# A change to a kernel

A Trainium2 kernel in raw Bass. Each change is traced through the code before it is run; then its result is given, and at the end why.

## The inputs

From the reference program:

~~~python
D_MODEL = 2048
BATCH = 1
SEQ = 256
DEPTH = 1
CHUNK = 64
H_A = 8
DK_A = 128
DV_A = 128
D_A = H_A * DK_A
H_B = 8
DH_B = 128
D_B = H_B * DH_B
N_PAST_CHUNKS = 8
BAND = N_PAST_CHUNKS + 1
REL_FUTURE = CHUNK - 1
REL_PAST = 2 * CHUNK - 1
N_REL = REL_FUTURE + REL_PAST + 1
D_FF = -(-8 * D_MODEL // (3 * 256)) * 256
N_IN = 4 * D_A + 3 * D_B + 2 * D_MODEL
EPS = 1e-6
HEAD_DIM = 128
MIX_WIDTH = D_MODEL
NSA_HEADS = MIX_WIDTH // 2 // HEAD_DIM
NSA_KV_GROUPS = 2
NSA_HPG = NSA_HEADS // NSA_KV_GROUPS
MOBA_HEADS = MIX_WIDTH // 2 // HEAD_DIM
CMP_LEN = 32
CMP_STRIDE = 16
CMP_HIDDEN = HEAD_DIM
SEL_LEN = 64
SEL_TOPK = 16
WINDOW = 512
MOBA_BLOCK = 256
MOBA_TOPK = 3
D_FF_2 = 4 * D_MODEL
ROPE_THETA = 10000.0
NSA_Q_CHUNK = 64
MOBA_Q_CHUNK = 16
NSA_Q_W = NSA_HEADS * HEAD_DIM
NSA_KV_W = NSA_KV_GROUPS * HEAD_DIM
NSA_GATE_W = 3 * NSA_HEADS
MOBA_W = MOBA_HEADS * HEAD_DIM
IN_WIDTHS = (NSA_Q_W,) + (NSA_KV_W,) * 6 + (NSA_GATE_W, MOBA_W, MOBA_W, MOBA_W)
def setup_inputs(seed=0):
    out = dict(first_inputs(seed))
    for name, value in second_inputs(seed + 1).items():
        if name != "x":
            out[name + "_2"] = value
    return out
def setup_inputs(seed=0):
    import zlib
    import numpy as np
    out = dict(_drawn_inputs(seed))
    spreads = {}
    factors = {'b_gate': 8.0,
     'norm_mix': 5.456,
     'norm_ffn': 15.317,
     'hgrn_lb_logits': 2.867,
     'hgrn_out_gain': 7.875,
     'q_gain': 8.0,
     'k_gain': 8.0,
     'rel_bias': 22.733,
     'b_ada_2': 12.529,
     'pre_norm_mix_2': 47.143,
     'post_norm_mix_2': 200.0,
     'cmp_k_pos_2': 64.0,
     'cmp_v_pos_2': 165.602,
     'pre_norm_ffn_2': 200.0,
     'post_norm_ffn_2': 200.0,
     'cmp_k_w1_2': 4.017,
     'cmp_k_w2_2': 4.114,
     'cmp_v_w1_2': 3.511,
     'cmp_v_w2_2': 2.873}
    for name, (base, spread) in spreads.items():
        noise = np.random.default_rng([zlib.crc32(name.encode()), seed]).standard_normal(out[name].shape)
        drawn = base * np.exp(spread * noise) if base else spread * noise
        out[name] = __import__('jax').numpy.asarray(drawn.astype(out[name].dtype))
    for name, factor in factors.items():
        out[name] = (out[name] * factor).astype(out[name].dtype)
    return out
~~~

## The kernel

This version passes the check below. Parts that the changes do not touch are left out, as marked.

~~~python
from contextlib import ExitStack
import numpy as np
import concourse.bass as bass
from concourse import mybir
F32 = mybir.dt.float32
F32R = mybir.dt.float32r
U8 = mybir.dt.uint8
ACT = mybir.ActivationFunctionType
ALU = mybir.AluOpType
AX = mybir.AxisListType
ds = bass.ds
P = 128
# ... lines 13 to 36 left out
GT = GCOL // P
# ... lines 38 to 126 left out
def build(nc, A, out, scratch):
    with ExitStack() as ctx:
# ... lines 129 to 131 left out
        def S(name):
            if name not in sems:
                sems[name] = ctx.enter_context(nc.semaphore(name))
            return sems[name]
# ... lines 136 to 203 left out
        def by_tile(ap, t, heads=slice(0, H)):
            v = ap.rearrange("p (t h s) -> p t h s", t=TT, h=H)[:, t, heads]
# ... lines 206 to 221 left out
        def head_block(dst, src, b):
            f, a = b // 4, b % 4
            o = dst[32 * f:32 * f + 32].rearrange("p (k s c) -> p k s c", s=4, c=32)[:, :, a]
            return o, bank(src, a, f).rearrange("p (k c) -> p k c", c=32)
# ... lines 226 to 261 left out
        heads = [b[:, i * 1024:(i + 1) * 1024] for b in (qm, km) for i in range(2)]
        head_banked = [blk(9)[:, i % 2 * 1024:(i % 2 + 1) * 1024] for i in range(4)]
# ... lines 264 to 402 left out
            group("w_in_2", DA, 8)
            pl.phase("qn")
            group("w_in_2", 0, 8)
            group("w_in_2", GCOL, 8)
            for u in range(8):
                load(wv["w_in_2"][:, u * KU:(u + 1) * KU, DA + GCOL:DA + 2 * GCOL])
                w = wv["cmp_v_w1_2" if u // 4 else "cmp_k_w1_2"]
                load(w[:, (u % 4) * 8:(u % 4 + 1) * 8, :], shape=8)
            group("w_in_2", DA + 2 * GCOL, 8)
            pl.phase("moba")
            with sp.Fori(0, 3) as i:
                pl.enter(i, 24, 0, 0, 1)
                for j in range(2):
                    for u in range(8):
                        c0 = DA + 3 * GCOL + N_GATE + j * GCOL
                        load(wv["w_in_2"][:, u * KU:(u + 1) * KU, ds(i * 2 * GCOL + c0, GCOL)])
            pl.leave(3, 24, 0, 0, 1)
            pl.ada = ()
            looped("w_o_2", 0, 4, 4)
            pl.phase("wo")
            for g in range(4):
                group("w_o_2", g * GCOL, 4, k0=8)
            def up(i):
                for j in range(2):
                    for u in range(8):
                        load(wv["w_up_2"][:, u * KU:(u + 1) * KU, ds(i * 2 * GCOL + j * GCOL, GCOL)])
            def down(i):
                for g in range(4):
                    for u in range(4):
                        load(wv["w_down_2"][:, ds(i * 8 + u * KU, KU), g * GCOL:(g + 1) * GCOL])
            pl.phase("ffn2_first")
            up(0)
            pl.phase("ffn2")
            up(1)
            down(0)
            with sp.Fori(0, 3) as i:
                pl.enter(i, 72, 0, 0, 1)
                for r in range(2):
                    pl.phase("ffn2")
                    up(i * 2 + (r + 2))
                    down(i * 2 + (r + 1))
            pl.leave(3, 72, 0, 0, 1)
            down(7)
            for t in range(TT):
                for c in range(4):
                    sp.wait_ge(S("x_done"), 4 * t + c + 1)
                    sp.dma_start(out[t * P:(t + 1) * P, c * GCOL:(c + 1) * GCOL], cols(X, c)[:, t]).then_inc(S("stored"), 16)
            sp.wait_ge(S("stored"), 128)
        @block.gpsimd
        def _(pool):
            def gate_bias(n):
                src = bass.AP(A["b_gate"].tensor, n * GCOL, [[0, P], [1, GCOL]])
                pool.dma_start(brow[n], src).then_inc(S(f"bias_in{n % 2}"), 16)
            pool.memset(ST, 0.0).then_inc(S("zeroed"), 1)
            pool.wait_ge(S("x_lo"), 8)
            pool.dma_start(lmaskf, A["lmask"]).then_inc(S("mask_in"), 16)
            pool.dma_start(ext[:, P:P + N_REL], A["rel_rev"]).then_inc(S("ext_in"), 16)
            pool.wait_ge(S("ext_full"), 2)
            pool.dma_start(scratch, ext).then_inc(S("ext_out"), 16)
            pool.wait_ge(S("ext_out"), 16)
            pool.wait_ge(S("c_done"), N_PAIRED)
            gate_bias(0)
            gate_bias(1)
            pool.wait_ge(S("o_mm"), 1)
            for n in (2, 3):
                pool.wait_ge(S("gate_lin"), n - 1)
                gate_bias(n)
            pool.wait_ge(S("hn_in"), 1)
            src = bass.AP(scratch.tensor, 0, [[1, P], [EXT, H], [1, T]])
            pool.dma_start(tiles(HK), src).then_inc(S("hk_in"), 16)
            for n in range(4, 8):
                pool.wait_ge(S("gate_lin"), n - 1)
                gate_bias(n)
            pool.wait_ge(S("att_s"), N_B)
            pool.dma_start(blk(10)[:, 1152:1664], A["rope"]).then_inc(S("rope_in"), 16)
            pool.wait_ge(S("gate_lin"), 8)
            pool.dma_start(X, A["x"].rearrange("(t p) n -> p t n", p=P)).then_inc(S("x_again"), 16)
            pool.wait_ge(S("merged"), 4)
            pool.dma_start(wg, wv["w_in_2"][:, :, DA + 3 * GCOL:DA + 3 * GCOL + N_GATE]).then_inc(S("wg_in"), 16)
            pool.dma_start(w2[:, 0], A["cmp_k_w2_2"]).then_inc(S("wg_in"), 16)
# ... lines 483 to 488 stand in the diff
                pool.wait_ge(S("row_out"), 16 * (n + 1))
# ... lines 490 to 495 stand in the diff
            row(0)
            pool.wait_ge(S("h_mod_lo"), 16)
            pool.memset(blk(0, 2), 0.0).then_inc(S("zeroed"), 1)
            pool.wait_ge(S("row_in"), 16)
            row(1)
        @block.scalar
        def _(act):
            pl = Place()
            def hi():
                s, v = pl.u % NRAW, pl.v % NSPLIT
                act.wait_ge(landed[s], 16 * (pl.u // NRAW + 1) + pl.ou * (16 // NRAW))
                if pl.v >= NSPLIT:
                    act.wait_ge(S("w_used"), pl.v + pl.ov - NSPLIT + 1)
                act.activation(whi[:, v], raw[:, s], ACT.Copy).then_inc(S("w_hi"), 1)
                pl.u += 1
                pl.v += 1
                if pl.follows():
                    pl.past()
            def group(units=8, hooks={}, begin=0):
                for u in range(begin, units):
                    hi()
                    if u in hooks:
                        hooks[u]()
                pl.g += 1
            def full(g, v):
                act.wait_ge(S("w_used"), v)
                return acc[:, g % 2]
            def root_table():
                act.activation(unused, epsc, ACT.Sqrt)
            SQUARED = {1: 0, 2: 4, 3: 8, 5: 11}
            def token_square(k, c, src, tiles=TT):
                at = SQUARED[k] + c
                if at > 1:
                    act.wait_ge(S("nm_sq"), at - 1)
                for t in range(tiles):
                    ins = act.activation(junk[:, c % 2, t], cols(src, c)[:, t], ACT.Square, accum_out=ssq[:, c, t:t + 1])
                ins.then_inc(S("nm_sq"), 1)
            def root(k):
                act.wait_ge(S("nm_tot"), k)
                act.activation(rs[:, k], tot, ACT.Sqrt, bias=epsc, scale=1.0 / D).then_inc(S("nm_root"), 1)
            def norm_hi(k, c, h32):
                act.wait_ge(S("h_ready"), 4 * (k - 1) + c + 1)
                act.activation(hH[:, 4 * c:4 * c + 4], h32[:, 4 * c:4 * c + 4], ACT.Copy).then_inc(S("h_hi"), 1)
            def modulated(index, shift):
                for u in range(8):
                    if u in (4, 6):
                        hi()
                    for j in (2 * u, 2 * u + 1):
                        act.wait_ge(S("h_mod"), 16 * (index - 2) + j + 1)
                        act.activation(hH[:, j], h32[:, j], ACT.Identity, bias=mod[:, shift + j:shift + j + 1])\
                           .then_inc(S("h_mod_hi"), 1)
            act.wait_ge(S("lb_step"), 1)
            act.activation(lb[:, 0:2], lb[:, 0:2], ACT.Exp).then_inc(S("lb_exp"), 1)
            for u in range(8):
                act.wait_ge(S(f"x_in{u}"), 16)
                for j in (2 * u, 2 * u + 1):
                    ins = act.activation(hH[:, j], x0[:, j], ACT.Identity, scale=V("norm_mix", 1, j))
                ins.then_inc(S("x_hi"), 1)
                hi()
            pl.g += 1
            def first_square(t):
                def run():
                    act.wait_ge(S(f"x_rows{t}"), 16)
                    act.activation(blk(6 + t), xn0[:, t], ACT.Square, accum_out=tot[:, t:t + 1]).then_inc(S("x_sq"), 1)
                return run
            def first_root():
                act.wait_ge(S("tables_in"), 16)
                act.wait_ge(S("x_sq"), TT)
                act.activation(rs[:, 0], tot, ACT.Sqrt, bias=epsc, scale=1.0 / D).then_inc(S("nm_root"), 1)
            def first_sigmoid():
                act.wait_ge(S("c_in"), 16)
                act.activation(blk(7), crow[:], ACT.Sigmoid).then_inc(S("c_sig"), 1)
            def evac_sig(g, v, dst, sem):
                def run():
                    if g == 0:
                        act.wait_ge(S("rs0_in"), 1)
                    a = tokens(full(g, v))
                    for t in range(TT):
                        ins = act.activation(dst[:, t], a[:, t], ACT.Sigmoid, scale=rs[:, 0, t:t + 1])
                    ins.then_inc(S(sem), 1)
                return run
            def evac_copy(g, v, dst, sem, scaled=True):
                def run():
                    a = tokens(full(g, v))
                    if scaled:
                        for t in range(TT):
                            ins = act.activation(dst[:, t], a[:, t], ACT.Identity, scale=rs[:, 0, t:t + 1])
                    else:
                        ins = act.activation(dst, a, ACT.Copy)
                    ins.then_inc(S(sem), 1)
                return run
            def q_copy(i):
                def run():
                    act.wait_ge(S("fq_turn"), 2 + i + 1)
                    src = acc[:, i].rearrange("p (h t s) -> p t h s", h=GT, t=TT)
                    for t in range(TT):
                        ins = act.activation(by_tile(qa, t, slice(GT * i, GT * (i + 1))), src[:, t], ACT.Copy)
                    ins.then_inc(S("q_in"), 1)
# ... lines 594 to 599 left out
                def run():
                    act.wait_ge(S("c_diff"), l)
                    k, q = dec[:, 0:TH], dec[:, TH:2 * TH]
                    src = q if l < N_PAIRED else Cb[:, TH:2 * TH]
                    act.activation(k, k, ACT.Exp, scale=-1.0)
                    act.activation(q, src, ACT.Exp).then_inc(S("c_exp"), 1)
                return run
            def values_copy():
                act.wait_ge(S("i_mm"), 1)
                act.activation(iav[:, 1], Wf[:, 1024:2048], ACT.Copy).then_inc(S("i_in"), 1)
# ... lines 610 to 614 left out
            def keys_copy():
                act.wait_ge(S("f_in"), 2)
                for t in range(TT):
                    ins = act.activation(even(kdiv, t), even(ka, t), ACT.Copy)
                ins.then_inc(S("first_level"), 1)
            def queries_copy():
                act.wait_ge(S("q_in"), 2)
                for t in range(TT):
                    ins = act.activation(even(qmul, t), even(qa, t), ACT.Copy)
# ... lines 624 to 646 left out
            def off_copy():
                act.wait_ge(S("lvl"), N_PAIRED + 1)
                act.activation(reversed_last(off.rearrange("p (h s) -> p h s", h=H)), Wf[:, 0:TH].rearrange("p (h s) -> p h s", h=H), ACT.Copy)\
                   .then_inc(S("off_in"), 1)
            def head_square(k):
                def run():
                    src = (ob, qb, kb)[k]
                    if k == 0:
                        act.wait_ge(S("o_mm"), 1)
                        act.wait_ge(S("ext_out"), 16)
                        act.activation(ob, Wf, ACT.Copy).then_inc(S("o_in"), 1)
                        act.wait_ge(S("o_in"), 1)
                    else:
                        act.wait_ge(S("hn_sum"), k)
                        act.wait_ge(S("qk_in"), 4)
                    act.activation(Cb, src, ACT.Square).then_inc(S("hn_sq"), 1)
                return run
            def head_root(k):
                def run():
                    act.wait_ge(S("hn_sum"), k + 1)
                    act.activation(rr[:, 0], rr[:, 2], ACT.Sqrt, bias=epsc, scale=1.0 / P).then_inc(S("hn_root"), 1)
# ... lines 668 to 674 left out
                def run():
                    x, g = ((qb, q_scale), (kb, V("k_gain")))[k - 1]
                    act.wait_ge(S("hn_turn"), k + 1)
                    act.activation(backward(x) if k == 1 else x.rearrange("p (j t) -> p j t", t=P),
                                   Wf.rearrange("p (j t) -> p j t", t=P), ACT.Identity, scale=g).then_inc(S("hn_done"), 1)
                return run
            def gate_sig(n, dst):
                def run():
                    act.wait_ge(S("gate_lin"), n + 1)
                    x = cols(dst, n % 4)
                    act.activation(x, x, ACT.Sigmoid).then_inc(S("gate_in"), 1)
# ... lines 686 to 692 left out
            def att(n, n0, n1):
                if n0 <= n - 3 < n1 and jobs[n - 3][7]:
# ... lines 695 to 697 left out
                    act.activation(backward(y) if kind == "bias" else y.rearrange("p (j t) -> p j t", t=P), src, ACT.Copy)\
                       .then_inc(S("att_y"), 1)
                    if n - 3 in pair_of:
# ... lines 701 to 706 left out
                        act.activation(pair_dst(p, (yH, yH, hH)), pair_src(p), ACT.Copy).then_inc(S("pair_hi"), 1)
                if n0 <= n - 2 < n1:
# ... lines 709 to 713 left out
                    act.activation(pt2[:, m % 2, 0:width], W[:, 2, 0:width], ACT.Copy).then_inc(S("att_pt"), 1)
# ... lines 715 to 735 left out
            def merged_hi(c):
                act.wait_ge(S("w_used"), PHASES["proj_b"][0])
                act.wait_ge(S("m_turn"), c + 1)
                act.activation(hH[:, 4 * c:4 * c + 4], tiles(turned), ACT.Copy).then_inc(S("m_hi"), 1)
# ... lines 740 to 758 left out
                def run():
                    act.wait_ge(S("x1"), c + 1)
                    token_square(1, c, X)
                return run
            def evac_x1(c):
                def run():
                    act.wait_ge(S("h_turn"), c + 1)
                    if c == 0:
                        act.wait_ge(S("m_lo"), 4)
                    for m in range(4):
                        j = 4 * c + m
                        ins = act.activation(mT[:, j], turned[:, m * T:(m + 1) * T], ACT.Identity,
                                             scale=V("norm_ffn", 1, j))
                    ins.then_inc(S("h_ready"), 1)
                return run
            def hi_x1(c):
                def run():
                    act.wait_ge(S("w_used"), PHASES["out"][0] + 24 + 2 * c + 2)
                    norm_hi(1, c, mT)
# ... lines 778 to 800 left out
            def product_hi(q):
                act.activation(in_banks(yH[:, q]), by_bank(gated_turned), ACT.Copy).then_inc(S("ff_hi"), 1)
            def shift(i, n):
                for b in range(i, i + n):
                    ins = act.activation(bank(gated_turned, b % 4, b // 4), bank(banked, b // 4, b % 4), ACT.Copy)
# ... lines 806 to 828 left out
                    hi()
                if down:
                    for _ in range(8):
                        hi()
                pl.g += 6 if down else 2
            ffn1(4, False, 0)
            with act.Fori(0, 10) as i:
                pl.enter(i, 32, 24, 6, 1)
                ffn1(0, True, i + 1)
            pl.leave(10, 32, 24, 6, 1)
            act.wait_ge(S("ff_bank"), 11)
            shift(0, 16)
            act.wait_ge(S("ff_moved"), 11)
            product_hi(slice(GT, 2 * GT))
            for _ in range(8):
                hi()
            pl.g += 4
            root_table()
            for c, ahead in enumerate((0, 2, 1, 1)):
                for _ in range(ahead):
                    hi()
                act.wait_ge(S("ff_sum"), 40 + c + 1)
                token_square(2, c, X, TT if c < 3 else 1)
            root(2)
            modulated(2, 0)
            act.wait_ge(S("wg_in"), 48)
            act.activation(wgh, wg, ACT.Copy).then_inc(S("wg_hi"), 1)
            def values(g, v, dst):
                def run():
                    act.wait_ge(S("w_used"), v)
                    act.activation(dst, tokens(acc[:, g % 2])[:, :, T:], ACT.Copy).then_inc(S("kv_in"), 1)
                return run
            def headed(e, g, dst, width=1024):
                def run():
                    act.wait_ge(S("rope_turn"), e + 1)
                    act.activation(dst, acc[:, g % 2, 0:width], ACT.Copy).then_inc(S("headed"), 1)
                return run
            v2, gg = PHASES["cmp_kv"][0], PHASES["cmp_kv"][1]
            group(begin=6)
            pl.phase("qn")
            def row_copy(n):
                def run():
                    act.wait_ge(S("row_mm"), n + 1)
                    act.activation(rowT, W[0:KT, 2, 0:P], ACT.Copy).then_inc(S("row_sb"), 1)
                return run
            group(hooks={3: values(gg, v2 + 8, roped[0][:, :, T:]), 6: headed(0, gg, blk(0, 0.5)), 7: row_copy(0)})
            def x_hi(kind):
                def run():
                    act.wait_ge(S("cx"), kind + 1)
                    src = cx[:, kind * 1024:kind * 1024 + 960].rearrange("p (l c) -> p l c", c=30)
                    act.activation(cxp[kind][:, :, 0], src, ACT.Copy).then_inc(S("cx_hi"), 1)
                return run
            def also(*fs):
                return lambda: [f() for f in fs]
            group(hooks={5: x_hi(0), 6: also(headed(1, gg + 1, qn[:, 0:1024]), x_hi(1))})
            def hid_sig():
                act.wait_ge(S("hid_sum"), 1)
                act.activation(hsg, hidS, ACT.Sigmoid).then_inc(S("hid_sig"), 1)
            def gates_rows():
                act.wait_ge(S("gates_mm"), 1)
                act.activation(gateT, W[0:2 * N_GATE, 2, 0:T], ACT.Copy).then_inc(S("gates_rows"), 1)
            def gates_copy():
                act.wait_ge(S("gates_turn"), 1)
                act.activation(gates[:].rearrange("p t n -> p (t n)"), W[:, 2, 0:TT * N_GATE], ACT.Sigmoid)\
                   .then_inc(S("gates_in"), 1)
            def kvc_copy():
                act.wait_ge(S("cmp_kv"), 1)
                act.activation(kcT.rearrange("p g c -> p (g c)"), W[:, 0, 0:2 * P], ACT.Copy)
                act.activation(vcm.rearrange("p g c -> p (g c)"), W[:, 0, 2 * P:4 * P], ACT.Copy)\
                   .then_inc(S("kvc_in"), 1)
            for u in range(8):
                hi()
                hi()
                if u == 4:
                    headed(2, gg + 2, qn[:, 1024:2048])()
                if u == 3:
                    gates_rows()
                if u == 7:
                    gates_copy()
            pl.g += 1
# ... lines 909 to 924 stand in the diff
                hooks = {}
                for u in ((4, 7) if j == 0 else (0, 2, 4, 6)):
                    hooks[u] = slot(n, N_B, N_N)
                    n += 1
                end = v2 + 48 + 8 * j
                if j == 0:
# ... lines 931 to 940 stand in the diff
                att(n, N_B, N_N)
                n += 1
            evac_copy(gg + 10, v2 + 96, halfv(vmv, 1), "vm_in", False)()
            att(n, N_B, N_N)
            assert n == N_N + 2
            pl.g += 1
            n = N_N
            gw, vw = PHASES["wo"][1], PHASES["wo"][0]
            def wo_copy(i):
                return evac_copy(gw + i, vw + 4 * (i + 1), cols(O, i), "wo_in", False)
            for i in range(1, 4):
                group(4, hooks={1: slot(n, N_N, N_M), 2: slot(n + 1, N_N, N_M),
                                3: also(wo_copy(i - 1), slot(n + 2, N_N, N_M))})
                n += 3
            pl.phase("wo")
            hi()
            hi()
            att(n, N_N, N_M)
            hi()
            hi()
            wo_copy(3)()
            att(n + 1, N_N, N_M)
            assert n + 1 == N_M + 2
            pl.g += 1
            def square_o(c):
                def run():
                    act.wait_ge(S("o_sum"), c + 1)
                    token_square(3, c, O)
                return run
            group(4)
            group(4, hooks={1: square_o(0)})
            group(4, hooks={1: square_o(1)})
            pl.phase("ffn2_first")
            square_o(2)()
            root_table()
            def half_square(t):
                act.wait_ge(S("o_half"), t + 1)
                act.activation(junk[:, 1, t], cols(O, 3)[:, t], ACT.Square, accum_out=ssq[:, 3, t:t + 1])\
                   .then_inc(S("half_sq"), 1)
            def half_root(k, t, n):
                act.wait_ge(S("half_tot"), n)
                act.activation(rs[:, k, t:t + 1], tot[:, t:t + 1], ACT.Sqrt, bias=epsc, scale=1.0 / D)\
                   .then_inc(S("half_root"), 1)
            def mixed_squares(t):
                for c in range(4):
                    act.wait_ge(S("x_mix"), 4 * t + c + 1)
                    if c >= 2:
                        act.wait_ge(S("mix_sq"), 4 * t + c - 1)
                    act.activation(junk[:, c % 2, t], cols(X, c)[:, t], ACT.Square, accum_out=ssq[:, c, t:t + 1])\
                       .then_inc(S("mix_sq"), 1)
            act.wait_ge(S("nm_sq"), 10)
            half_square(0)
            half_root(3, 0, 1)
            hi()
            mixed_squares(0)
            half_square(1)
            half_root(4, 0, 2)
            half_root(3, 1, 3)
            hi()
            mixed_squares(1)
            half_root(4, 1, 4)
            hi()
            modulated(3, 48)
            def turned_hi(n, h, dst):
                act.wait_ge(S("f2_turn"), 2 * n - 1 + h)
                act.activation(dst[:, 4 * h:4 * h + 4], tiles(act_turned[h]), ACT.Copy).then_inc(S("f2_hi"), 1)
            def first_part(n, h):
                act.activation(gtmp, UP[h], ACT.Relu).then_inc(S("f2_relu"), 1)
            def up(begin, n, prev):
                for u in range(begin, 4):
                    hi()
                if prev:
                    act.wait_ge(S("w_used"), pl.v + pl.ov - 4)
                    turned_hi(n, 0, yH)
                behind = 3 if prev and not begin else 8 - max(4, begin)
                if prev and begin:
                    behind = 7
                for _ in range(behind):
                    hi()
                if prev:
# ... lines 1021 to 1079 left out
        def _(pe):
# ... lines 1081 to 1083 left out
            def group(units, xh, xl, free, k0=0, ready=None, mid=None, hooks={}, a=None, tile=None):
# ... lines 1085 to 1087 left out
                for u in range(units):
# ... lines 1089 to 1091 left out
                    def products(x, w, start, stop):
                        for k in range(KU):
# ... lines 1094 to 1096 left out
                            first = start and u == 0 and k == 0
                            last = stop and u == units - 1 and k == KU - 1
                            wt = w[:, v, k * GCOL:(k + 1) * GCOL]
                            for t in range(TT):
                                ins = mm(a[:, t * GCOL:(t + 1) * GCOL], x[:, kt, t * P:(t + 1) * P], wt, first, last)
# ... lines 1102 to 1116 left out
            def halved_group(units, xh, xl, free, ready=None, a=None):
# ... lines 1118 to 1120 left out
                for t in range(TT):
                    for u in range(units):
                        v = (pl.v + u) % NSPLIT
                        def products(x, w, start, stop):
                            for k in range(KU):
                                kt = u * KU + k
                                first = start and u == 0 and k == 0
                                last = stop and u == units - 1 and k == KU - 1
                                ins = mm(a[:, t * GCOL:(t + 1) * GCOL], x[:, kt, t * P:(t + 1) * P],
                                         w[:, v, k * GCOL:(k + 1) * GCOL], first, last)
# ... lines 1131 to 1144 left out
                def run(u):
                    if u % 2 == 0:
                        pe.wait_ge(S(part), 4 * (index - 1) + u // 2 + 1)
# ... lines 1148 to 1154 left out
                def run():
                    pe.wait_ge(S("row_cols"), n + 1)
                    pe.transpose(W[0:KT, 2, 0:P], modA[:, a], ident).then_inc(S("row_mm"), 1)
# ... lines 1158 to 1163 left out
                    def run():
                        pe.wait_ge(S(summed[0]), summed[1][c])
                        if c >= 2:
                            pe.wait_ge(S("h_mod"), 16 * (index - 2) + 4 * (c - 2) + 4)
                        turn(cols(X, c), odd if c % 2 else turned, "h_turn")
# ... lines 1169 to 1181 left out
                def run(u):
                    pe.wait_ge(S("h_mod_lo"), 8 * (index - 2) + u + 1)
                return run
            def mod_tile(index):
                def run(kt):
                    pe.wait_ge(S("h_mod_hi"), 16 * (index - 2) + kt + 1)
# ... lines 1188 to 1224 left out
                def run():
                    pe.wait_ge(S("sig_f" if e < 2 else "q_silu"), e % 2 + 1)
                    for m in range(GT):
                        for t in range(TT):
                            ins = pe.transpose(acc[:, e % 2, m * T + t * P:m * T + (t + 1) * P],
                                               fq[e % 2][:, t, m * P:(m + 1) * P], ident)
                    ins.then_inc(S("fq_turn"), 1)
                return run
            def head_turn(k):
                def run():
                    pe.wait_ge(S("hn_in"), k + 1)
                    if k == 1:
                        pe.wait_ge(S("y_lo"), 1)
                    if k == 2:
                        pe.wait_ge(S("hn_done"), 1)
                    x = tokens((ob, qb, kb)[k])
                    for h in range(H):
                        for t in range(TT):
                            ins = pe.transpose(Wf[:, h * T + t * P:h * T + (t + 1) * P], x[:, t, h * P:(h + 1) * P], ident)
                    ins.then_inc(S("hn_turn"), 1)
                return run
            def att(n, n0, n1):
# ... lines 1247 to 1274 left out
                if n0 <= n < n1:
# ... lines 1276 to 1278 left out
                    elif n >= N_N:
                        pe.wait_ge(S("rope_moved"), 4)
# ... lines 1281 to 1294 left out
            def also(*fs):
                return lambda: [f() for f in fs]
# ... lines 1297 to 1326 left out
            def pair_ready(first):
                def run(u):
                    pe.wait_ge(S("pair_lo"), first + u + 1)
# ... lines 1330 to 1338 left out
                def run():
                    pe.wait_ge(S("merged"), c + 1)
                    if c:
                        pe.wait_ge(S("m_lo"), c)
                    turn(cols(M, c), turned, "m_turn")
# ... lines 1344 to 1381 left out
            def rope_turn(e, g, heads=GT):
                def run():
                    pe.wait_ge(S("roped"), e + 1)
                    for m in range(heads):
                        for t in range(TT):
                            ins = pe.transpose(acc[:, g % 2, m * T + t * P:m * T + (t + 1) * P],
                                               roped[e][:, t, m * P:(m + 1) * P], ident)
                    ins.then_inc(S("rope_turn"), 1)
# ... lines 1390 to 1437 left out
            hooks = {u: also(cmp_unit(u // 4, u % 4), also_sel.get(u, lambda: None)) for u in range(8)}
# ... lines 1439 to 1444 left out
            for j in range(6):
# ... lines 1446 to 1449 left out
                if j == 5:
# ... lines 1451 to 1454 left out
                    hooks[7] = also(hooks[7], slot(n, N_B, N_N))
# ... lines 1456 to 1474 left out
            def down2(n, free, hooks={}, last=False):
                pe.wait_ge(S("f2_lo"), 2 * n)
                for g in range(3 if last else 4):
                    group(4, hH if last else yH, hL if last else yL, free[g], hooks=hooks.get(g, {}), a=DOWN[g])
                if last:
                    halved_group(4, hH, hL, free[3], a=DOWN[3])
            def ffn2(n):
                pl.phase("ffn2")
                first, second = ("f2_sum", 4 * n - 5) if n > 1 else ("f2_relu", 1), ("f2_sum", 4 * n - 4) if n > 1 else ("f2_relu", 2)
                group(8, hH, hL, (first,), a=UP[0])
# ... lines 1485 to 1495 left out
        def _(dve):
# ... lines 1497 to 1634 left out
            def forget(i):
                def run():
                    dve.wait_ge(S("fq_turn"), i + 1)
                    f = Cb.rearrange("p (t h s) -> p t h s", t=TT, h=H)
                    heads = slice(GT * i, GT * (i + 1))
# ... lines 1640 to 1644 left out
                    for t in range(TT):
                        dve.tensor_scalar(by_tile(ka, t, heads), f[:, t, heads], -1.0, 1.0, ALU.mult, ALU.add)
                    for t in range(TT):
                        c = f[:, t, heads]
# ... lines 1649 to 1662 left out
                def run():
                    dve.wait_ge(S(signal), i + 1)
                    for t in range(TT):
                        ins = dve.scalar_tensor_tensor(out=dst[:, t], in0=tokens(acc[:, g % 2])[:, t],
                                                       scalar=rs[:, 0, t:t + 1], in1=dst[:, t],
                                                       op0=ALU.mult, op1=ALU.mult)
                    ins.then_inc(S(done), 1)
# ... lines 1670 to 1711 left out
                def run():
                    take(l - 1)
                    diff(l)
                return run
            def decayed(l):
                def run():
                    dve.wait_ge(S("c_exp"), l + 1)
                    k, q = dec[:, 0:TH], dec[:, TH:2 * TH]
                    if l < N_PAIRED:
                        b = 1 << l
                        k, q = packed(k, b), packed(q, b)
                        dve.tensor_tensor(k, k, earlier(ka, b), ALU.mult)
                        dve.tensor_tensor(q, q, later(qa, b), ALU.mult).then_inc(S("c_done"), 1)
                    else:
                        dve.tensor_tensor(k, k, ka[:, 0:TH], ALU.mult)
                        dve.tensor_tensor(q, q, qa[:, TH:2 * TH], ALU.mult).then_inc(S("c_done"), 1)
                return run
            def also(*fs):
                return lambda: [f() for f in fs]
# ... lines 1731 to 1745 left out
                def run():
                    dve.wait_ge(S("hn_sq"), k + 1)
                    if k:
                        dve.wait_ge(S("hn_root"), k)
                    dve.tensor_reduce(rr[:, 2], Cb.rearrange("p (j d) -> p j d", d=P), AX.X, ALU.add)\
                       .then_inc(S("hn_sum"), 1)
                return run
            def head_apply(k):
                def run():
                    dve.wait_ge(S("hn_root"), k + 1)
                    then(dve.reciprocal(rr[:, 1], rr[:, 0]))
                    x = (ob, qb, kb)[k].rearrange("p (j d) -> p j d", d=P)
                    if k == 0:
                        then(dve.tensor_tensor(ob, ob, ga, ALU.mult))
                    dve.tensor_tensor(x, x, rr[:, 1].unsqueeze(2).to_broadcast([P, 2 * H, P]), ALU.mult)\
                       .then_inc(S("hn_in"), 1)
# ... lines 1762 to 1769 left out
                def run():
                    g = PHASES["gate_a"][1] + n if n < 4 else PHASES["gate_b"][1] + n - 4
                    v = PHASES["gate_a"][0] + 8 * (n + 1) if n < 4 else PHASES["gate_b"][0] + 8 * (n - 3)
                    dve.wait_ge(S("w_used"), v)
                    dve.wait_ge(S(f"bias_in{n % 2}"), 16 * (n // 2 + 1))
                    if n == 0:
                        dve.wait_ge(S("c_done"), N_PAIRED)
                    for t in range(TT):
                        ins = dve.scalar_tensor_tensor(out=cols(dst, n % 4)[:, t], in0=tokens(acc[:, g % 2])[:, t],
                                                       scalar=rs[:, 0, t:t + 1], in1=brow[n],
                                                       op0=ALU.mult, op1=ALU.add)
                    ins.then_inc(S("gate_lin"), 1)
# ... lines 1782 to 1827 left out
                def run():
                    m = cols(M, i)
                    dve.wait_ge(S("gate_in"), i + 1)
                    dve.wait_ge(S("w_used"), PHASES["proj_a"][0] + 4 * (i + 1))
                    dve.tensor_tensor(m, m, tokens(acc[:, (PHASES["proj_a"][1] + i) % 2]), ALU.mult).then_inc(S("pa_in"), 1)
                return run
            def by_gate_b(i):
                def run():
                    g, m = cols(sgb, i), cols(M, i)
                    dve.wait_ge(S("gate_in"), i + 5)
                    dve.wait_ge(S("w_used"), PHASES["proj_b"][0] + 4 * (i + 1))
                    dve.tensor_tensor(g, g, tokens(acc[:, (PHASES["proj_b"][1] + i) % 2]), ALU.mult).then_inc(S("pb_in"), 1)
                    dve.wait_ge(S("pb_in"), i + 1)
                    dve.wait_ge(S("pa_in"), i + 1)
                    dve.tensor_tensor(m, m, g, ALU.add).then_inc(S("merged"), 1)
# ... lines 1843 to 1860 left out
                def run():
                    if i == 0:
                        dve.wait_ge(S("x_again"), 16)
                    dve.wait_ge(S("w_used"), PHASES["out"][0] + 8 * (i + 1))
                    x = cols(X, i)
                    dve.tensor_tensor(x, x, tokens(acc[:, (PHASES["out"][1] + i) % 2]), ALU.add).then_inc(S("x1"), 1)
# ... lines 1867 to 1973 left out
            def rotated(e, g, v, heads=GT):
                def run():
# ... lines 1976 to 1980 left out
                    h = lambda x: x[:, :, 0:heads * P].rearrange("p t (h d) -> p t h d", d=P)
                    if e == 0:
                        dve.wait_ge(S("rope_in"), 16)
                    tab = lambda name: tokens(rope[name]).unsqueeze(2).to_broadcast([P, TT, heads, P])
# ... lines 1985 to 1991 left out
            def head_turns(i):
                def run():
                    if i >= 2:
                        dve.wait_ge(S("rope_moved"), i - 1)
                    bank_turn(blk(7)[:, 0:1024], head_banked[i], ("roped", 5 + i + 1), "rope_bank")
                return run
            def blocks(kind):
                def run():
                    dve.wait_ge(S("headed"), 1)
                    base = arena[:, 0:1]
                    src = bass.AP(base.tensor, base.offset + kind * 2 * T,
                                  [list(base.ap[0]), [1, CMP_LEN], [T, 2], [CMP_STRIDE, N_CMP]])
                    pos = V("v_pos" if kind else "k_pos", CMP_LEN)
                    pos = bass.AP(pos.tensor, pos.offset, [list(pos.ap[0]), [1, CMP_LEN], [0, 2], [0, N_CMP]])
                    o = cx[:, kind * 1024:kind * 1024 + 960].rearrange("p (l g c) -> p l g c", g=2, c=N_CMP)
                    dve.tensor_tensor(o, src, pos, ALU.add).then_inc(S("cx"), 1)
                return run
            def blocks_low(kind):
                def run():
                    src = cx[:, kind * 1024:kind * 1024 + 960].rearrange("p (l c) -> p l c", c=30)
                    dve.wait_ge(S("cx_hi"), kind + 1)
                    dve.tensor_tensor(cxp[kind][:, :, 1], src, cxp[kind][:, :, 0].bitcast(F32), ALU.subtract)\
                       .then_inc(S("cx_lo"), 1)
# ... lines 2015 to 2037 left out
            group(hooks={3: also(hidden_rows, rotated(3, gg + 3, v2 + 39, 2)), 5: hidden})
            pl.phase("moba")
            n = N_B
            for j in range(6):
# ... lines 2042 to 2045 left out
                if j == 0:
                    hooks[3] = also(rotated(4, gg + 4, v2 + 48, 2), hooks[3])
                elif j <= 4:
                    hooks[4] = also(rotated(4 + j, gg + 4 + j, v2 + 48 + 8 * j), head_turns(j - 1))
# ... lines 2050 to 2067 left out
                def run():
                    dve.wait_ge(S("wo_in"), i + 1)
                    dve.wait_ge(S("w_used"), PHASES["wo"][0] + 16 + 4 * (i + 1))
                    o = cols(O, i)
                    dve.tensor_tensor(o, o, tokens(acc[:, (PHASES["wo"][1] + i) % 2]), ALU.add).then_inc(S("o_sum"), 1)
                return run
            def by_row(c, summed, rows):
                def run():
                    dve.wait_ge(S(summed[0]), summed[1] + c + 1)
                    dve.wait_ge(S("row_in"), 16 * rows)
                    r = rowB[:, c * GCOL:(c + 1) * GCOL].unsqueeze(1).to_broadcast([P, TT, GCOL])
                    dve.tensor_tensor(cols(OB, c), cols(O, c), r, ALU.mult).then_inc(S("by_row"), 1)
# ... lines 2080 to 2263 left out
~~~

## The check

Each version is built for the chip and then run in the instruction-level simulator with its race detector on. The run must end, and the outputs must be finite and agree with the reference within bounds. A version can fail by a data race, a semaphore race, a deadlock, NaN or inf, wrong values, a read of memory that it has not written, or a refusal by the build. The simulator fills memory that was never written with NaN and refuses most reads of bytes that still belong to an earlier tile.

## Change 1, to the kernel above

~~~diff
--- before.py
+++ after.py
@@ -483,6 +483,12 @@
             pool.dma_start(w2[:, 1], A["cmp_v_w2_2"]).then_inc(S("wg_in"), 16)
             pool.wait_ge(S("h_mod_lo"), 8)
             pool.memset(hid.rearrange("p k g c -> p (k g c)"), 0.0).then_inc(S("zeroed"), 1)
+            def head_moves():
+                for i in range(4):
+                    pool.wait_ge(S("rope_bank"), i + 1)
+                    for b in range(16):
+                        ins = pool.tensor_copy(*head_block(heads[i], head_banked[i], b))
+                    ins.then_inc(S("rope_moved"), 1)
             def row(n):
                 pool.wait_ge(S("row_sb"), n + 1)
                 pool.dma_start(bass.AP(scratch.tensor, 0, [[P, KT], [1, P]]), rowT).then_inc(S("row_out"), 16)
@@ -490,6 +496,7 @@
                 if n:
                     pool.wait_ge(S("by_row"), 5)
                 else:
+                    head_moves()
                     pool.wait_ge(S("att_pv"), N_M)
                 pool.dma_start(rowB, bass.AP(scratch.tensor, 0, [[0, P], [1, D]])).then_inc(S("row_in"), 16)
             pool.wait_ge(S("hk_in"), 16)
@@ -909,16 +916,6 @@
             group(hooks={3: values(gg + 3, v2 + 39, vsel), 4: hid_sig, 6: headed(3, gg + 3, arena[:, 1024:1536], GCOL),
                          7: kvc_copy})
             pl.phase("moba")
-            def head_shift(i, first, count):
-                def run():
-                    if first == 0:
-                        act.wait_ge(S("rope_bank"), i + 1)
-                    for b in range(first, first + count):
-                        o, x = head_block(heads[i], head_banked[i], b)
-                        ins = act.activation(o, x, ACT.Copy)
-                    if first + count == 16:
-                        ins.then_inc(S("rope_moved"), 1)
-                return run
             act.wait_ge(S("row_out"), 16)
             n = N_B
             for j in range(6):
@@ -931,10 +928,8 @@
                     hooks[3] = values(gg + 4, end, vwin)
                     hooks[5] = headed(4, gg + 4, arena[:, 1536:2048], GCOL)
                 elif j == 5:
+                    act.wait_ge(S("rope_bank"), 4)
                     hooks[3] = evac_copy(gg + 9, end, halfv(vmv, 0), "vm_in", False)
-                if j >= 2:
-                    for u in range(8):
-                        hooks[u] = also(head_shift(j - 2, 2 * u, 2), hooks.get(u, lambda: None))
                 group(hooks=hooks)
             for u in range(4):
                 hi()
~~~

### Trace

1. The diff, in order.
 - Pool block, first hunk: defines `head_moves()`. It makes four rounds of a `rope_bank` wait and 16 `pool.tensor_copy` calls from `head_banked[i]` (in `blk(9)`) to `heads[i]` (halves of `qm` and `km`), with one `rope_moved` increment per round.
 - Pool block, second hunk: calls `head_moves()` inside `row(0)`, after the `row_out` wait and before `att_pv` reaches N_M.
 - ACT block, third hunk: removes `head_shift`, which held the same copies, the wait `rope_bank >= i + 1` and the `rope_moved` increment.
 - ACT block, fourth hunk: adds `act.wait_ge(S("rope_bank"), 4)` at j == 5 and drops the attachment of shifts to the hooks at j = 2..5.
 - No PSUM, semaphore name or allocation is added.

2. Counts. Old: j = 2, 3, 4, 5 gave i = 0..3. At each j, u = 0..7 covered b = 0,1 up to 14,15, and the increment stood at `first + count == 16`. New: i = 0..3, b = 0..15, with the increment on the copy of b = 15. Both make 64 copies with the same (dst, src, b). `rope_moved` ends at 4, with increments from one engine only. The waits `rope_moved >= i - 1` on DVE and `rope_moved >= 4` on PE keep their meaning. No second incrementer remains, because the ACT definition is gone, so no wait can be met by a different increment.

3. Operands. `head_banked` is `blk(9)[:, i % 2 * 1024:(i % 2 + 1) * 1024]`, and the destinations are `dst[32 * f:32 * f + 32]`. The destinations `qm`, `km` serve the old ACT copies and are viewed as `[32, k, 32]` for each a. All PSUM seen in these blocks is named `acc`, `W` or `Wf`, while `blk` is the target of Pool DMAs and a Pool memset, so it is SBUF. Could a Pool operand be in PSUM, which GpSimd cannot touch? `qm` and `km` are declared in left-out lines. The MoBA heads are stored to be read by PE, which reads only SBUF, so they are in SBUF too.

4. Partitions. Output starts are 0, 32, 64 or 96, on dim 0. The input is `bank(src, a, f)`; its definition is left out, but its a index differs from f, so the copy may move between 32-partition groups. The Trainium skill, on the GPSIMD engine, describes ordinary elementwise work as split over cores of 16 partitions each and warns of a Pool instruction that reads partitions another core wrote in the preceding Pool instruction. Does that warning bite? The source `blk(9)` is written by DVE in `bank_turn`, not by Pool, and each round waits on `rope_bank` first. No Pool copy reads what another Pool copy wrote. The page does not say whether input and output may start in different groups for this copy; the printed lines hold no refusal.

5. Completion. The increment is on the 16th copy alone. Does it cover the other 15? By the skill an instruction completes when all eight cores are done, and a core starts instruction N+1 only when it has finished its share of N; idle cores send a dummy. So the completion of b = 15 follows every core's earlier shares.

6. Reuse of `head_banked`. DVE `head_turns(0)` writes half 0 with `rope_bank` 1; `head_turns(1)` writes half 1 with 2. `head_turns(2)` waits `rope_moved >= 1`, meaning round 0 on Pool has read half 0, and then overwrites it. `head_turns(3)` waits `rope_moved >= 2`. Pool round 2 waits `rope_bank >= 3`, round 3 waits 4. Both directions stay closed across the engine change, since they were semaphores between two engines before.

7. Readers of `heads`. PE waits `pe.wait_ge(S("rope_moved"), 4)` under `elif n >= N_N`. That covers all 64 writes. No later read of `qm` or `km` by ACT is printed.

8. Deadlock. Pool in `row(0)`: `row_sb >= 1` comes from `row_copy(0)` on ACT, in the group after `pl.phase("qn")`, before "moba". `row_out` reaches 16, which releases ACT's `act.wait_ge(S("row_out"), 16)`; the DMA is issued before `head_moves()`, so that wait is not trapped. Pool then waits `rope_bank` 1..4, given by DVE at j = 1..4, where `hooks[4]` holds `head_turns(j - 1)`. At j = 3, DVE needs `rope_moved` 1, which needs only `rope_bank` 1. At j = 4 it needs 2, which needs 2. ACT at j = 5 needs `rope_bank` 4, which needs no ACT instruction from that j or later in the printed lines: the fourth turn needs `roped` 9, whose projection is the j = 4 group, and ACT's weight splits for j = 4 are already issued.

9. Does anything before `rope_bank` 4 need Pool work now delayed? What follows in Pool is the wait for `att_pv` N_M, the `rowB` DMA, the memset of `blk(0, 2)` after `h_mod_lo` 16, and `row(1)`. Already the N_M wait lay beyond PE's `rope_moved >= 4`, since jobs N_N..N_M follow it. So `head_moves()` finishes before that wait can pass anyway, and no cycle appears.

10. Waits removed from ACT. `rope_bank` 1, 2 and 3 at j = 2, 3, 4, and 4 at j = 5, u = 0. The printed write that could have leaned on them is `evac_copy(gg + 9, end, halfv(vmv, 0), ...)` at j = 5, u = 3, and its partner for half 1. The new line puts `rope_bank >= 4` before both, so every `bank_turn` read of `blk(7)[:, 0:1024]` and its write to `blk(9)` are over, as before.

11. Could `vmv` overlap `blk(9)`? In the old order the evacuation at u = 3 ran after shifts 0..7 of round 3 and before shifts 8..15, which still read `head_banked[3]`, so half 0 could not cover that half. Half 1 ran after all shifts; now only `rope_bank` 4, not `rope_moved` 4, precedes it. The placement of `vmv` is left out, and no printed line shows an overlap. The new wait names the turn's completion, which suits the source `blk(7)`.

12. Earlier writes. Pool round 0 may start once `rope_bank` is 1, somewhat before ACT's old place at j = 2. Who used `qm` before? Those lines are left out. `rope_bank` 1 follows `roped` 6, which follows the j = 1 projection on PE, so PE is past the earlier groups and their compression hooks; the old ACT write had about the same bound.

13. Weighing. Counts, reuse, readers and progress all close. The riskiest new access is Pool's read of `head_banked` while DVE refills it, closed by `dve.wait_ge(S("rope_moved"), i - 1)`; next is the unseen placement of `vmv`, with `act.wait_ge(S("rope_bank"), 4)` in front. The forecast is that the version passes, with a residual chance of a race in memory placed in unseen lines.

Verdict before the run: it passes the check (chance of passing: 74 in 100).

### Result

The version passed the check. It also gave the right result on a Trainium2 chip.

## Why change 1 passed

A near version deadlocked:

~~~text
DeadlockException: Deadlock detected!
simulate(): machine quiescent with 49 timeline(s) still parked — deadlock:
  core 0 I-11467: parked on SemWait { wait: SyncWait { sync_type: semaphore, id: 149, ant_name: Some("w_hi"), wait_mode: sem_ge_imm, wait_value: Some(553), wait_reg: None }, receive_overhead_ns: 29 }
  core 0 I-18378: parked on SemWait { wait: SyncWait { sync_type: semaphore, id: 149, ant_name: Some("w_hi"), wait_mode: sem_ge_imm, wait_value: Some(553), wait_reg: None }, receive_overhead_ns: 7 }
~~~

From that version to this one:

~~~diff
--- before.py
+++ after.py
@@ -484,4 +484,10 @@
             pool.wait_ge(S("h_mod_lo"), 8)
             pool.memset(hid.rearrange("p k g c -> p (k g c)"), 0.0).then_inc(S("zeroed"), 1)
+            def head_moves():
+                for i in range(4):
+                    pool.wait_ge(S("rope_bank"), i + 1)
+                    for b in range(16):
+                        ins = pool.tensor_copy(*head_block(heads[i], head_banked[i], b))
+                    ins.then_inc(S("rope_moved"), 1)
             def row(n):
                 pool.wait_ge(S("row_sb"), n + 1)
@@ -491,11 +497,7 @@
                     pool.wait_ge(S("by_row"), 5)
                 else:
+                    head_moves()
                     pool.wait_ge(S("att_pv"), N_M)
                 pool.dma_start(rowB, bass.AP(scratch.tensor, 0, [[0, P], [1, D]])).then_inc(S("row_in"), 16)
-            for i in range(4):
-                pool.wait_ge(S("rope_bank"), i + 1)
-                for b in range(16):
-                    ins = pool.tensor_copy(*head_block(heads[i], head_banked[i], b))
-                ins.then_inc(S("rope_moved"), 1)
             pool.wait_ge(S("hk_in"), 16)
             row(0)
~~~

The risky place is Pool's program order. ACT stops at `act.wait_ge(S("row_out"), 16)` before its "moba" groups. `rope_bank` first rises in DVE's `head_turns(0)`, attached at j == 1 behind weight splits that ACT must issue first.

The near version placed the four rounds ahead of `row(0)`. Pool therefore waited at `rope_bank` 1 before issuing the DMA that increments `row_out`. ACT waited for `row_out`, and DVE's turn waited for ACT's splits: a cycle. The message fits: I-11467 and I-18378 are parked on `w_hi` >= 553, and `w_hi` is ACT's increment. That they belong to PE and DVE is likely; the message does not name the engines or Pool's wait.

Here `row(0)` issues the store with `.then_inc(S("row_out"), 16)`, waits for it, and only then calls `head_moves()`. ACT is free before Pool waits on the turns. The call also precedes `pool.wait_ge(S("att_pv"), N_M)`, which lies beyond PE's `rope_moved` 4; placing the call after that wait would close another cycle (not run).

Refill of the two source halves stays guarded by DVE's `rope_moved >= i - 1`. The deciding rule comes from the code: one queue passes its waits in order.

The trace in hindsight. The forecast was right. Step 8 decided it: "the DMA is issued before `head_moves()`, so that wait is not trapped."

Step 8 is false in "whose projection is the j = 4 group": `rotated(8, gg + 8, v2 + 80)` reads the group issued at j = 3, since gg + 10 ends at v2 + 96 after j = 5. Step 12 is false in "follows the j = 1 projection": `roped` 6 is e = 5, gg + 5, v2 + 56, the j = 0 group. The progress argument survives, because DVE's j = 4 hook needs no ACT split from j = 5. Step 3 is false in "All PSUM seen in these blocks is named `acc`, `W` or `Wf`": PE also writes through `a=UP[0]` and `a=DOWN[g]`, and ACT reads `UP[h]`. That `blk` is SBUF still holds, because a DMA writes it.

Steps 3, 4, 11 and 12 leaned on left-out placements or the unseen `bank`; the simulator and chip passes showed no fault there.

To carry over. When work moves to another engine's queue, list the increments that queue issues after the new waits, and check that none is needed, through any engine, to satisfy those waits.
